# Rescheduling of the residual-seeding matmuls and the PT transposes inside the down projection of the last light expert turn

A Trainium2 kernel in raw Bass, reviewed for correctness before it was run.

## The reference

~~~python
import math
import jax
import jax.numpy as jnp
from jax import lax
import numpy as np
D_MODEL = 1024
BATCH = 1
SEQ = 256
DEPTH = 2
MEM_LEN = 256
POOL_WIDTH = D_MODEL // 2
POOL_GROUPS = 4
POOL_WINDOWS = (2, 4, 8, 16)
POOL_GROUP_IN = POOL_WIDTH // POOL_GROUPS
POOL_GROUP_OUT = D_MODEL // POOL_GROUPS
CONV_WIDTH = D_MODEL // 2
CONV_KERNEL = 31
IN_COLS = POOL_WIDTH + 2 * CONV_WIDTH + 2 * D_MODEL
N_XHEADS = 4
XHEAD_DIM = D_MODEL // N_XHEADS
D_FF = 2816
N_EXPERTS = 8
TOP_K = 2
N_DENSE = (DEPTH + 1) // 2
N_MOE = DEPTH // 2
EPS = 1e-6
kernel_name = "hybrid_pool_conformer_xattn_moe_trunk"
def rmsnorm(x, g):
    xf = x.astype(jnp.float32)
    y = xf * lax.rsqrt(jnp.mean(xf * xf, axis=-1, keepdims=True) + EPS)
    return (y * g.astype(jnp.float32)).astype(x.dtype)
def layernorm(x, g, b):
    xf = x.astype(jnp.float32)
    mu = jnp.mean(xf, axis=-1, keepdims=True)
    var = jnp.mean(jnp.square(xf - mu), axis=-1, keepdims=True)
    y = (xf - mu) * lax.rsqrt(var + EPS)
    return (y * g.astype(jnp.float32) + b.astype(jnp.float32)).astype(x.dtype)
def causal_multiscale_pool(u, w_pool, pool_scale):
    B, S, _ = u.shape
    ug = u.reshape(B, S, POOL_GROUPS, POOL_GROUP_IN).astype(jnp.float32)
    cs = jnp.cumsum(ug, axis=1)
    t = jnp.arange(1, S + 1, dtype=jnp.float32)
    outs = []
    for g, w in enumerate(POOL_WINDOWS):
        c = cs[:, :, g]
        lag = jnp.pad(c, ((0, 0), (w, 0), (0, 0)))[:, :S]
        cnt = jnp.minimum(t, float(w))[None, :, None]
        outs.append((c - lag) / cnt - ug[:, :, g])
    pooled = jnp.stack(outs, axis=2).astype(u.dtype)
    y = jnp.einsum('bsgc,gcd->bsgd', pooled, w_pool)
    return y.reshape(B, S, D_MODEL) * pool_scale
def conformer_conv(v, w_dw, b_dw, ln_g, ln_b, w_pw):
    a, b = jnp.split(v, 2, axis=-1)
    u = a * jax.nn.sigmoid(b)
    u = lax.conv_general_dilated(
        u, w_dw, window_strides=(1,), padding=[(CONV_KERNEL - 1, 0)],
        dimension_numbers=('NWC', 'WIO', 'NWC'),
        feature_group_count=CONV_WIDTH) + b_dw
    u = jax.nn.silu(layernorm(u, ln_g, ln_b))
    return u @ w_pw
def memory_cross_attention(h, m, w_q, w_kv, w_o):
    B, S, _ = h.shape
    M = m.shape[1]
    q = (h @ w_q).reshape(B, S, N_XHEADS, XHEAD_DIM)
    k, v = jnp.split(m @ w_kv, 2, axis=-1)
    k = k.reshape(B, M, N_XHEADS, XHEAD_DIM)
    v = v.reshape(B, M, N_XHEADS, XHEAD_DIM)
    s = jnp.einsum('bshd,bmhd->bhsm', q, k).astype(jnp.float32) * (XHEAD_DIM ** -0.5)
    p = jax.nn.softmax(s, axis=-1).astype(v.dtype)
    o = jnp.einsum('bhsm,bmhd->bshd', p, v).reshape(B, S, D_MODEL)
    return o @ w_o
def swiglu(h, w_gu, w_down):
    g, u = jnp.split(h @ w_gu, 2, axis=-1)
    return (jax.nn.silu(g) * u) @ w_down
def moe_swiglu(h, w_router, b_router, w_gu, w_down):
    B, S, D = h.shape
    tok = h.reshape(B * S, D)
    logits = tok.astype(jnp.float32) @ w_router.astype(jnp.float32) + b_router.astype(jnp.float32)
    top_v, top_i = lax.top_k(logits, TOP_K)
    gates = jax.nn.softmax(top_v, axis=-1)
    combine = jnp.sum(jax.nn.one_hot(top_i, N_EXPERTS, dtype=jnp.float32) * gates[..., None], axis=1)
    out = jnp.zeros((B * S, D), jnp.float32)
    for e in range(N_EXPERTS):
        out = out + combine[:, e:e + 1] * swiglu(tok, w_gu[e], w_down[e]).astype(jnp.float32)
    return out.reshape(B, S, D).astype(h.dtype)
def setup_inputs(seed: int = 0) -> dict:
    key = jax.random.key(seed)
    ks = iter(jax.random.split(key, 32))
    f32 = jnp.float32
    def w(shape, fan_in):
        return jax.random.normal(next(ks), shape, f32) * (fan_in ** -0.5)
    def gain(shape):
        return 1.0 + 0.01 * jax.random.normal(next(ks), shape, f32)
    def bias(shape):
        return 0.01 * jax.random.normal(next(ks), shape, f32)
    return {
        "x": jax.random.normal(next(ks), (BATCH, SEQ, D_MODEL), f32),
        "mem": jax.random.normal(next(ks), (BATCH, MEM_LEN, D_MODEL), f32),
        "g_mix": gain((DEPTH, D_MODEL)),
        "w_in": w((DEPTH, D_MODEL, IN_COLS), D_MODEL),
        "w_pool": w((DEPTH, POOL_GROUPS, POOL_GROUP_IN, POOL_GROUP_OUT), POOL_GROUP_IN),
        "pool_scale": 1.0 + 0.02 * jax.random.normal(next(ks), (DEPTH, D_MODEL), f32),
        "w_dw": w((DEPTH, CONV_KERNEL, 1, CONV_WIDTH), CONV_KERNEL),
        "b_dw": bias((DEPTH, CONV_WIDTH)),
        "conv_ln_g": gain((DEPTH, CONV_WIDTH)),
        "conv_ln_b": bias((DEPTH, CONV_WIDTH)),
        "w_conv_out": w((DEPTH, CONV_WIDTH, D_MODEL), CONV_WIDTH),
        "w_mix_out": w((DEPTH, D_MODEL, D_MODEL), D_MODEL),
        "g_xattn": gain((DEPTH, D_MODEL)),
        "g_mem": gain((DEPTH, D_MODEL)),
        "w_xq": w((DEPTH, D_MODEL, D_MODEL), D_MODEL),
        "w_xkv": w((DEPTH, D_MODEL, 2 * D_MODEL), D_MODEL),
        "w_xo": w((DEPTH, D_MODEL, D_MODEL), D_MODEL),
        "g_ffn": gain((DEPTH, D_MODEL)),
        "w_ffn_gu": w((N_DENSE, D_MODEL, 2 * D_FF), D_MODEL),
        "w_ffn_down": w((N_DENSE, D_FF, D_MODEL), D_FF),
        "w_router": w((N_MOE, D_MODEL, N_EXPERTS), D_MODEL),
        "b_router": bias((N_MOE, N_EXPERTS)),
        "w_moe_gu": w((N_MOE, N_EXPERTS, D_MODEL, 2 * D_FF), D_MODEL),
        "w_moe_down": w((N_MOE, N_EXPERTS, D_FF, D_MODEL), D_FF),
        "g_final": gain((D_MODEL,)),
    }
def reference(x, mem, g_mix, w_in, w_pool, pool_scale, w_dw, b_dw, conv_ln_g, conv_ln_b,
              w_conv_out, w_mix_out, g_xattn, g_mem, w_xq, w_xkv, w_xo, g_ffn,
              w_ffn_gu, w_ffn_down, w_router, b_router, w_moe_gu, w_moe_down, g_final):
    split_at = [POOL_WIDTH, POOL_WIDTH + 2 * CONV_WIDTH]
    for i in range(DEPTH):
        h = rmsnorm(x, g_mix[i])
        u_pool, v_conv, gate_logits = jnp.split(h @ w_in[i], split_at, axis=-1)
        gate_pool, gate_conv = jnp.split(jax.nn.sigmoid(gate_logits), 2, axis=-1)
        y_pool = causal_multiscale_pool(u_pool, w_pool[i], pool_scale[i])
        y_conv = conformer_conv(v_conv, w_dw[i], b_dw[i], conv_ln_g[i], conv_ln_b[i], w_conv_out[i])
        x = x + (gate_pool * y_pool + gate_conv * y_conv) @ w_mix_out[i]
        h = rmsnorm(x, g_xattn[i])
        m = rmsnorm(mem, g_mem[i])
        x = x + memory_cross_attention(h, m, w_xq[i], w_xkv[i], w_xo[i])
        h = rmsnorm(x, g_ffn[i])
        if i % 2 == 0:
            x = x + swiglu(h, w_ffn_gu[i // 2], w_ffn_down[i // 2])
        else:
            x = x + moe_swiglu(h, w_router[i // 2], b_router[i // 2], w_moe_gu[i // 2], w_moe_down[i // 2])
    return rmsnorm(x, g_final)
_drawn_inputs = setup_inputs
def setup_inputs(seed=0):
    import zlib
    import numpy as np
    out = dict(_drawn_inputs(seed))
    spreads = {}
    factors = {'g_mix': 3.067,
     'conv_ln_g': 6.317,
     'conv_ln_b': 4.026,
     'g_xattn': 8.0,
     'g_mem': 8.0,
     'g_final': 185.002,
     'g_ffn': 8.0,
     'b_router': 64.0}
    for name, (base, spread) in spreads.items():
        noise = np.random.default_rng([zlib.crc32(name.encode()), seed]).standard_normal(out[name].shape)
        drawn = base * np.exp(spread * noise) if base else spread * noise
        out[name] = jnp.asarray(drawn.astype(out[name].dtype))
    for name, factor in factors.items():
        out[name] = (out[name] * factor).astype(out[name].dtype)
    return out
~~~

## The kernel before

This version passed the check below.

Parts that the change does not touch are left out, as marked.

~~~python
import math
from contextlib import ExitStack
import concourse.bass as bass
from concourse import mybir
F32 = mybir.dt.float32
F32R = mybir.dt.float32r
I32 = mybir.dt.int32
ALU = mybir.AluOpType
ACT = mybir.ActivationFunctionType
X_AXIS = mybir.AxisListType.X
P = 128
EPS = 1e-6
UNIT = 2048
RING_A = 4
RING_M = 11
HL = 3
WARM = 7
WARM_UP = (11, 7)
HALF = P // 2
LIGHT = (1, 3, 5, 7)
LOOP_FROM = 6
SEGS = ((0, 512), (512, 512), (1024, 384))
TURN_T = {22: 1, 23: 2, 24: 3, 26: 4, 28: 5}
TURN_ROWS = {27: 0, 29: 1}
GATED_AT = (20, 21, 21, 22, 23, 24)
HT_AT = (21, 22, 24, 26, 28, 30)
ROWS_AT = (28, 30)
class BankPlan:
    def __init__(self):
        self.used = [0] * 8
        self.of = {}
        self.before = {}
        self.last = [None] * 8
    def add(self, label, bank):
        self.used[bank] += 1
        assert label not in self.of, label
        self.of[label] = (bank, self.used[bank])
        self.before[label], self.last[bank] = self.last[bank], label
def stream_plan(depth, n_blocks):
    units = []
# ... lines 41 to 70 left out
def trunk(nc, x, mem, g_mix, w_in, w_pool, pool_scale, w_dw, b_dw, conv_ln_g, conv_ln_b, w_conv_out,
          w_mix_out, g_xattn, g_mem, w_xq, w_xkv, w_xo, g_ffn, w_ffn_gu, w_ffn_down, w_router,
          b_router, w_moe_gu, w_moe_down, g_final, out):
    DEPTH, D = g_mix.shape
    S = x.shape[1]
    KC = D // P
    NT = S // P
    CW = w_dw.shape[3]
    CC = CW // P
    TAPS = w_dw.shape[1]
    PAD = TAPS - 1
    WINDOWS = (2, 4, 8, 16)
    PPAD = max(WINDOWS)
    NH = 4
    HD = D // NH
    FF = w_ffn_down.shape[1]
    FB = 256
    NB = FF // FB
    NE = w_moe_gu.shape[1]
    VROWS = 4 * DEPTH * KC + DEPTH * KC + 3 * DEPTH * CC
    assert (D, S, CW, DEPTH, NE) == (1024, 256, 512, 2, 8) and NB * FB == FF and VROWS <= P
    units = stream_plan(DEPTH, NB)
    NA = len(units)
    index = {u: n for n, u in enumerate(units)}
    NM = 3 * RING_M
    NS = len(SEGS)
    MP = -(-FF // 512)
    MWID = [min(512, FF - 512 * j) for j in range(MP)]
    LAP = [lap_parts(u, FF) for u in range(RING_M)]
    LAST_ROW = [LAP[u][-1][0] for u in range(RING_M)]
# ... lines 101 to 109 left out
    V_BANK, COUT_BANK, MIX_BANK = (6, 0), 2, (6, 4)
    XT_BANK = (4, 5, 6, 7, 0)
# ... lines 112 to 177 left out
    GATHER_BANK = (1, 6, 7, 4)
# ... lines 179 to 182 left out
    M_BANK = (0, 5, 2, 1, 6, 7)
    ROWS_BANK = (0, 1)
    SC_BANK = (0, 5, 2, 6)
    LIGHT_ROWS = (1, 4)
    LIGHT_G, LIGHT_U = M_BANK[0:NS], M_BANK[3:3 + NS]
# ... lines 188 to 194 left out
    with ExitStack() as ctx:
        def sb(name, shape, dt=F32):
            return ctx.enter_context(nc.sbuf_tensor(name, shape, dt))
        def sem(name):
            return ctx.enter_context(nc.semaphore(name))
        bank = [ctx.enter_context(nc.psum_tensor(f"bank{b}", [P, 512], F32)) for b in range(8)]
        bank_full = [sem(f"bank_full{b}") for b in range(8)]
        def share(*users):
            made = []
            for tensors in users:
                with ExitStack() as scope:
                    made += [scope.enter_context(nc.sbuf_tensor(n, s, d)) for n, s, d in tensors]
# ... lines 207 to 210 left out
        QKV = RING_A * UNIT
# ... lines 212 to 244 left out
        WL = sb("WL", [P, HL, UNIT], F32R)
# ... lines 246 to 259 left out
        XH, XF = share([("XH", [P, KC, S], F32R)], [("XF", [P, KC, S], F32)])
# ... lines 261 to 270 left out
        PM = sb("PM", [P, NT, P])
# ... lines 272 to 274 left out
        PT = PTf[:, 0:NT, P:2 * P]
# ... lines 276 to 297 left out
        SEL = chosen[:, :].bitcast(F32).rearrange("p (t e) -> p t e", t=NT)
# ... lines 299 to 303 left out
        KEY, CAP, SLOT, SPILL = LOG[:, 0], LOG[:, 1], L2[:, 0], L2[:, 1]
        ABOVE, FEW, OVER, FINAL = BEATEN[:, 0], BEATEN[:, 1], BEATS[:, 0], BEATS[:, 1]
# ... lines 306 to 316 left out
        xrows = nc.dram_tensor("xrows", [2 * NE * P, D], F32).ap()
# ... lines 318 to 325 left out
        GC = {"mix": 0, "xattn": DEPTH * KC, "mem": 2 * DEPTH * KC, "ffn": 3 * DEPTH * KC}
# ... lines 327 to 385 left out
        NEXT_AT = (3, 5)
        HOT_STEPS = 1 + 2 * NT
        LIGHT_DOWN_SEM = (8, 9, 10, 0, 1, 2, 3, 4, 5, 6, 7)
        LIGHT_DOWN_ROW = [None, 0, 1] + [(u * UNIT - 1) // FF for u in range(3, RING_M)]
        head_landed = sem("head_landed")
        DOWN_SEM = (0, 1, 2, 8, 3, 4, 5, 9, 6, 7, 10)
        turn_hot = sem("turn_one_hot")
        light_rows, PT_turned = sem("light_rows_turned"), sem("PT_turned")
        ROUTE_RANK, ROUTE_DIFF, ROUTE_COUNT, ROUTE_PICK, ROUTE_SORT = 9, 12, 13, 14, 24
        DISPATCH_STEPS = 41
        POOL_STEPS = 2 + 3 * CC
# ... lines 397 to 450 left out
        def light_through(stage, k, nth):
            last = k == (10 if stage == 2 else KC - 1)
            if last:
                return (light_y, nth + 1) if stage == 2 else (light_gu, nth * 2 * NS + stage * NS + NS)
            return light_used, nth * 24 + 7 * stage + k + 1
# ... lines 456 to 460 left out
        XN = {("mix", 0): 0, ("mem", 0): 1, ("mix", 1): 2, ("ffn", 1): 3}
        def xadd(L, stage, i):
            return 12 * L + {"mix": 0, "xo": 4, "ffn": 8}[stage] + i + 1
        def read(label):
# ... lines 465 to 478 left out
            L = r[0]
# ... lines 480 to 549 left out
        def light_cols(stage, c, w):
            tile, at = light_place(stage, c)
            last_tile, last = light_place(stage, c + w - 1)
            assert tile is last_tile and last == at + w - 1
            return tile[:, at:at + w]
        def light_unit(u):
# ... lines 556 to 719 left out
        LANDS = {"gu": 32}
# ... lines 721 to 890 left out
        def _(act):
# ... lines 892 to 908 left out
            BY_HALF = [(m, t) for m in range(2) for t in range(NT)]
            BY_TILE = [(m, t) for t in range(NT) for m in range(2)]
            def norm_hi(kind, L, pieces=range(4)):
                N = norm_id(kind, L)
# ... lines 913 to 919 left out
            def mix_hi(L, b):
                N = norm_id("mix", L)
# ... lines 922 to 975 left out
            for n, (kind, L, j) in enumerate(units):
# ... lines 977 to 1008 left out
                if (kind, L, j) in (("b", 0, 1), ("gu", 0, 5)):
                    ML = 0 if kind == "b" else 1
# ... lines 1011 to 1107 left out
                if (kind, L, j) == ("xo", 1, 3):
                    N = norm_id("ffn", 1)
# ... lines 1110 to 1157 left out
            def rows_hi(b, turn, rows_full, whole, half):
# ... lines 1159 to 1166 left out
                if whole:
                    a.activation(XH[:, 4 * b:4 * b + 4, 0:P], rows_T(b, turn), ACT.Copy).then_inc(g_hi, 1)
            def light_scalar(turn, nth, last=False):
                for j in range(NS):
                    act.wait_ge(light_gu, nth * 2 * NS + j + 1)
                    a.activation(light_sg(j), bank[LIGHT_G[j]][:, 0:SEGS[j][1]], ACT.Silu).then_inc(light_silu, 1)
                for j, (o, w) in enumerate(SEGS):
                    act.wait_ge(light_T, nth * NS + j + 1)
                    a.activation(hTf[:, o:o + w], bank[LIGHT_G[j]][:, 0:w], ACT.Copy).then_inc(light_hT, 1)
                if last:
                    act.wait_ge(PT_turned, 1)
                    a.activation(PT, bank[LIGHT_ROWS[0]][:, 0:S].rearrange("p (t s) -> p t s", t=NT),
# ... lines 1179 to 1183 left out
                a.activation(ysb[:, 0:512], bank[3][:, :], ACT.Copy).then_inc(y_out, 2)
                if last:
                    return
                act.wait_ge(y_out, upto(turn, 2, 4))
# ... lines 1188 to 1265 left out
        def _(dve):
# ... lines 1267 to 1290 left out
            def norm_lo(kind, L, pieces=range(4)):
                N = norm_id(kind, L)
# ... lines 1293 to 1300 left out
            def mix_lo(L, b):
                N = norm_id("mix", L)
# ... lines 1303 to 1400 left out
            for n, (kind, L, j) in enumerate(units):
# ... lines 1402 to 1431 left out
                if (kind, L, j) in (("pin", 0, 0), ("gu", 0, 5)):
                    ML = 0 if kind == "pin" else 1
# ... lines 1434 to 1514 left out
                if (kind, j) == ("q", 1):
                    N = norm_id("xattn", L)
# ... lines 1517 to 1710 left out
            def one_hot_next(turn, nth):
# ... lines 1712 to 1722 left out
                for t in range(NT):
                    v.scalar_tensor_tensor(PM[:, t, :], iota[:, :], turn_slot[:, NT + t:NT + t + 1], PM[:, t, :],
                                           ALU.is_equal, ALU.add).then_inc(turn_hot, 1)
            def light_vector(turn, nth, last=False):
                if last:
                    dve.wait_ge(dispatch, DISPATCH_STEPS)
                    for t in range(NT):
# ... lines 1730 to 1737 left out
                for j, (o, w) in enumerate(SEGS):
                    dve.wait_ge(light_silu, nth * NS + j + 1)
                    dve.wait_ge(light_gu, nth * 2 * NS + NS + j + 1)
                    v.tensor_tensor(light_sg(j), light_sg(j), bank[LIGHT_U[j]][:, 0:w], ALU.mult).then_inc(light_h, 1)
                if not last:
                    for b in range(2):
                        rows_lo(b, turn, True, False)
# ... lines 1745 to 1794 left out
            N = norm_id("final", 0)
# ... lines 1796 to 1818 left out
        def _(pe):
# ... lines 1820 to 1878 left out
            def other_vectors():
# ... lines 1880 to 1883 left out
                R = TAPS * CC
# ... lines 1885 to 2112 left out
                        q_part(L, 2, 1, range(KC))
                    elif j == 3:
                        q_part(L, 3, 0, range(KC))
                        score(L, 2)
                        q_part(L, 3, 1, range(KC))
                        prob_T(L, 0)
                        prob_T(L, 1)
                        score(L, 3)
                        pe.wait_ge(v_lo, L + 1)
                        weigh(L, 0)
                        prob_T(L, 2)
                        weigh(L, 1)
                        prob_T(L, 3)
                        weigh(L, 2)
                        weigh(L, 3)
                elif kind == "xo":
                    token_major(n, kind, L, j, XH, XL, j < 2 and (lambda k: (o_lo, 4 * L + k // 2 + 1)),
                                router=(L, j) == (1, 3))
                    if (L, j) == (1, 2):
                        for i in range(2):
                            ps = claim(("xT", i))
                            for t in range(NT):
                                pe.wait_ge(x_add, xadd(1, "xo", t))
                                for c in range(2):
                                    kk = 2 * i + c
                                    ins = te.transpose(ps[:, c * S + t * P:c * S + t * P + P],
                                                       xs[:, t, kk * P:kk * P + P], ident[:, :])
                            done(ins, ("xT", i))
                    if (L, j) == (0, 2):
                        x_T("ffn", L, "xo", 0)
                elif kind == "gu":
                    b = j // 2
                    wh, wl = split(n)
                    wh = wh.rearrange("p (k n) -> p k n", k=4)
                    wl = wl.rearrange("p (k n) -> p k n", k=4)
                    for t in range(NT):
                        label = ("gu", L, b, t)
                        ps = claim(label) if j % 2 == 0 else bk(label)
                        ts = slice(t * P, t * P + P)
                        for k in range(4):
                            kk = 4 * (j % 2) + k
                            if b == 0 and t == 0:
                                pe.wait_ge(ht_lo, 4 * norm_id("ffn", L) + kk // 2 + 1)
                            ins = mm3(ps[:, :], XH[:, kk, ts], XL[:, kk, ts], wh[:, k, :], wl[:, k, :],
                                      kk == 0, kk == KC - 1)
                        if j % 2:
                            done(ins, label)
                        if j == 0 and t == 0:
                            x_T("ffn", L, "xo", 1)
                    if j % 2 == 0:
                        ins.then_inc(unit_used, 1)
                elif kind == "down":
                    def last_hT():
                        label = ("hT", L, NB - 1)
                        ps = claim(label)
                        for t in range(NT):
                            pe.wait_ge(h_ready, 2 * (NB - 1) + t + 1)
                            for c in range(2):
                                ins = te.transpose(ps[:, c * S + t * P:c * S + t * P + P], hh[:, t, c * P:c * P + P],
                                                   ident[:, :])
                        done(ins, label)
                    pe.wait_ge(hT_lo, j + 1)
                    wh, wl = split(n)
                    wh = wh.rearrange("p (k n) -> p k n", k=2)
                    wl = wl.rearrange("p (k n) -> p k n", k=2)
                    for t in range(NT):
                        if t and j == NB - 2:
                            last_hT()
                        if t and j == NB - 1:
                            pe.wait_ge(hT_lo, NB + 1)
                        for m in range(2):
                            label = ("ffn", L, m, t)
                            ps = claim(label) if j == 0 else bk(label)
                            for k in range(2):
                                ts = slice(t * P, t * P + P)
                                ms = slice(m * 512, m * 512 + 512)
                                ins = mm3(ps[:, :], hTh[:, k, ts], hTl[:, k, ts], wh[:, k, ms], wl[:, k, ms],
                                          j == 0 and k == 0, j == NB - 1 and k == 1)
                            if j == NB - 1:
                                done(ins, label)
                    if j < NB - 1:
                        ins.then_inc(unit_used, 1)
                hb = 0 if (kind, j) == ("gu", 2) else j + 1 if (kind == "down" and j < NB - 2) else None
                if hb is not None:
                    label = ("hT", L, hb)
                    ps = claim(label)
                    for t in range(NT):
                        pe.wait_ge(h_ready, 2 * hb + t + 1)
                        for c in range(2):
                            ins = te.transpose(ps[:, c * S + t * P:c * S + t * P + P], hh[:, t, c * P:c * P + P],
                                               ident[:, :])
                    done(ins, label)
            logits(0, range(4, KC))
            pe.wait_ge(x_add, xadd(1, "xo", 3))
            late_xT(3, 1, (4, 5))
            late_xT(4, 1, (6, 7))
            logits(1, (2, 3))
            pe.wait_ge(xT_late, 2)
            logits(1, (4, 5))
            pe.wait_ge(xT_late, 3)
            done(logits(1, (6, 7)), ("logits",))
            fill(WARM)
            pe.wait_ge(c_count, 2)
            pe.wait_ge(sel_ready, 3)
            ps = claim(("rank",))
            te.matmul(ps[:, 0:2 * NE], upper_r[:, :], chosen[:, :], start=True, stop=False, skip_group_check=True)
            done(te.matmul(ps[:, NE:2 * NE], ones_r[:, :], chosen[:, 0:NE], start=False, stop=True,
                           skip_group_check=True), ("rank",))
            ps = claim(("count",))
            te.matmul(ps[:, 0:NE], ones_r[:, :], chosen[:, 0:NE], start=True, stop=False)
            done(te.matmul(ps[:, 0:NE], ones_r[:, :], chosen[:, NE:2 * NE], start=False, stop=True), ("count",))
            fill(2)
            def gather(b):
                ps = claim(("gather", b))
                for t in range(NT):
                    pe.wait_ge(PM0_ready, t + 1)
                    for c in range(2):
                        kk = 2 * b + c
                        ins = te.matmul(ps[:, c * 2 * P:c * 2 * P + P], xs[:, t, kk * P:kk * P + P], PM[:, t, :],
                                        start=(t, c) == (0, 0), stop=(t, c) == (NT - 1, 1), skip_group_check=True)
                done(ins, ("gather", b))
            for b in range(4):
                gather(b)
            def claim_m(label, turn):
                prev = per.before[label]
                back = prev is None
                prev = prev or per.last[per.of[label][0]]
                if back and isinstance(turn, int) and turn == 0:
                    pe.wait_ge(*read(plan.last[per.of[label][0]]))
                else:
                    pe.wait_ge(*mread(prev, back, turn))
                return mbk(label)
            def done_m(ins, label):
                ins.then_inc(bank_full[per.of[label][0]], 1)
            def rows_m(b, turn, ps, halves=False):
                if isinstance(turn, int) and turn == 0:
                    pe.wait_ge(first_rows, 16)
                else:
                    pe.wait_ge(xg_in, turn // 2 * 16 if halves else upto(turn, 16, -16 * (LOOP_FROM // 2)))
                rows = ysb if halves else xg
                for c in range(2 if halves else 4):
                    n = (2 if halves else 4) * b + c
                    ins = te.transpose(ps[:, c * P:c * P + P], rows[:, n * P:n * P + P], ident[:, :])
                return ins
            def gather_next(b, chunks, nth):
                pe.wait_ge(turn_hot, HOT_STEPS * (nth + 1))
                for c in chunks:
                    kk = 4 * b + c
                    for t in range(NT):
                        ins = te.matmul(bank[LIGHT_ROWS[b]][:, c * P:c * P + P], xn[:, t, kk * P:kk * P + P], PM[:, t, :],
                                        start=(c, t) == (0, 0), stop=(c, t) == (3, NT - 1), skip_group_check=True)
                return ins
            def light_tensor(turn, nth, last=False):
                def both(outs, lefts, rights, start, stop, shared=False):
                    for r in range(2):
                        ins = te.matmul(outs[r * HALF:r * HALF + HALF], lefts, rights[r], start=start, stop=stop,
                                        skip_group_check=shared)
                    return ins
                for stage, banks in enumerate((LIGHT_G, LIGHT_U)):
                    for r in range(KC):
                        if stage == 0 and r in (0, 2):
                            pe.wait_ge(g_lo, upto(turn, 2, 3 + r // 2))
                        if r == 0:
                            pe.wait_ge(slot_landed if stage else spare_landed, 16 * nth + 16)
                        pe.wait_ge(*light_row_in(stage, r, turn, nth))
                        for j, a0, w in light_pieces(stage, r):
                            f, end = SEGS[j][0] + a0, a0 + w == SEGS[j][1]
                            ins = both(bank[banks[j]][:, a0:a0 + w], XF[:, r, P:P + HALF],
                                       [light_cols(stage, r * FF + h * (FF // 2) + f, w) for h in range(2)],
                                       r == 0 and a0 == 0, r == KC - 1, True)
                            if r == KC - 1 and end:
                                ins.then_inc(light_gu, 1)
                        if r < KC - 1:
                            ins.then_inc(light_used, 1)
                for j, (o, w) in enumerate(SEGS):
                    pe.wait_ge(light_h, nth * NS + j + 1)
                    for c in range(w // P):
                        f = c // 2 * 2 * P
                        cols = light_sg(j)[:, f + c % 2:f + 2 * P:2] if 4 * j + c < 10 else light_sg(j)[:, f:f + P]
                        ins = te.transpose(bank[LIGHT_G[j]][:, c * P:c * P + P], cols, ident[:, :])
                    ins.then_inc(light_T, 1)
                pe.wait_ge(y_out, upto(turn, 2, 2))
                for u in range(11):
                    if u in (0, 2, 4):
                        pe.wait_ge(light_hT, nth * NS + u // 2 + 1)
                    pe.wait_ge(*light_down_in(u, turn, nth))
                    w = light_unit(u)
                    for k in range(2):
                        if (u, k) == (10, 1):
                            pe.wait_ge(last_half, 16 * nth + 16)
                        o = (2 * (u % 5) + k) * P + u // 5 * HALF if u < 10 else 10 * P + k * HALF
                        ins = both(bank[3], hTf[:, o:o + HALF],
                                   (w[:, k * 1024:k * 1024 + 512], w[:, k * 1024 + 512:k * 1024 + 1024]),
                                   (u, k) == (0, 0), (u, k) == (10, 1))
                    ins.then_inc(light_y if u == 10 else light_used, 1)
                    if u in NEXT_AT and not last:
                        half = NEXT_AT.index(u)
                        ins = gather_next(0, range(2 * half, 2 * half + 2), nth)
                        if half:
                            ins.then_inc(light_rows, 1)
                    if u in (1, 3, 5, 7) and last:
                        if u == 1:
                            pe.wait_ge(early_add, 4 * NT)
                        r = (u - 1) // 2
                        m, t = divmod(r, 2)
                        if r != 2:
                            te.matmul(bank[SC_BANK[r]][:, :], ident[:, :], xs[:, t, m * 512:m * 512 + 512], start=True,
                                      stop=False)
                    if u == 6 and last:
                        pe.wait_ge(PM_ready, 1)
                        for t in range(NT):
                            ins = te.transpose(bank[LIGHT_ROWS[0]][:, t * P:t * P + P], PM[:, t, :], ident[:, :])
                        ins.then_inc(PT_turned, 1)
                if not last:
                    gather_next(1, range(4), nth).then_inc(light_rows, 1)
            def keep_clock(turn, count):
                pe.wait_ge(g_lo, upto(turn, 2, 3))
                ps = claim_m(("g", MP - 1), turn)
                for i in range(count):
                    te.matmul(ps[:, :], XH[:, 0, 0:P], XH[:, 0:4, 0:P], start=True, stop=True)
            def turn_tensor(turn, first=False):
                def hT_m(j):
                    pe.wait_ge(h_ready, heavy(turn, MP, 2 * NB + j + 1))
                    ps = claim_m(("hT", j), turn)
                    for c in range(MWID[j] // P):
                        f = c // 2 * 2 * P
                        ins = te.transpose(ps[:, c * P:c * P + P], heavy_sg(j)[:, f + c % 2:f + 2 * P:2], ident[:, :])
                    done_m(ins, ("hT", j))
                if not first:
                    keep_clock(turn, 8)
                for i in range(NM):
                    lap, u = divmod(i, RING_M)
                    if lap == 2 and u % 2 == 0:
                        pe.wait_ge(hT_lo, heavy(turn, MP, NB + 1 + u // 2 + 1))
                    halves = i == 0 and not first
                    if halves:
                        pe.wait_ge(lo_half, heavy(turn, 1, 1))
                    else:
                        pe.wait_ge(lo_ready, heavy(turn, NM, NA + i + 1))
                    wh, wl = WH[:, (NA + i) % HL, :], WL[:, (NA + i) % HL, :]
                    if lap < 2:
                        kind = "gu"[lap]
                        for r, j, o, f, w in LAP[u]:
                            if halves and o == 1024:
                                pe.wait_ge(lo_ready, heavy(turn, NM, NA + 1))
                            if r == 0:
                                claim_m((kind, j), turn)
                            if lap == 0 and (j, f) == (0, 0) and (r % 2 == 0 if first else r in (0, 4)):
                                pe.wait_ge(g_lo, r // 2 + 1 if first else upto(turn, 2, 3 + r // 4))
                            ins = mm3(mbk((kind, j))[:, f:f + w], XH[:, r, 0:P], XL[:, r, 0:P], wh[:, o:o + w],
                                      wl[:, o:o + w], r == 0, r == KC - 1 and f + w == MWID[j])
                            if r == KC - 1 and f + w == MWID[j]:
                                done_m(ins, (kind, j))
                            if (kind, r, j, f + w) == ("u", KC - 1, MP - 2, 512):
                                hT_m(0)
                        if u < RING_M - 1:
                            ins.then_inc(unit_used, 1)
                        continue
                    wh = wh.rearrange("p (k n) -> p k n", k=2)
                    wl = wl.rearrange("p (k n) -> p k n", k=2)
                    opens, final = u == 0, u == RING_M - 1
                    for m in range(2):
                        ps = claim_m(("y", m), turn) if opens else bank[3 + m]
                        ms = slice(m * 512, m * 512 + 512)
                        for k in range(2):
                            ks = slice((u % 4 * 2 + k) * P, (u % 4 * 2 + k) * P + P)
                            ins = mm3(ps[:, :], hThm[:, ks], hTlm[:, ks], wh[:, k, ms], wl[:, k, ms],
                                      opens and k == 0, final and k == 1)
                        if final:
                            done_m(ins, ("y", m))
                    if not final:
                        ins.then_inc(unit_used, 1)
                    if i in TURN_T:
                        hT_m(TURN_T[i])
                    if i in TURN_ROWS:
                        b = TURN_ROWS[i]
                        done_m(rows_m(b, turn, claim_m(("rowsT", b), turn), isinstance(turn, int)), ("rowsT", b))
            turn_tensor(0, True)
            for turn in range(1, LOOP_FROM):
                if turn in LIGHT:
                    light_tensor(turn, LIGHT.index(turn))
                else:
                    turn_tensor(turn)
            pe.wait_ge(nit_ready, 1)
            n = pe.value_load(n_it[0:1, 0:1], min_val=NE - 1, max_val=2 * NE - 1)
            with pe.Fori(LOOP_FROM, n) as it:
                turn_tensor(it)
            light_tensor(n, LIGHT.index(NE - 1), True)
            pe.wait_ge(PT_ready, 1)
            pe.wait_ge(y_out, upto(n, 2, 4))
            for r in (0, 2, 1, 3):
                m, t = divmod(r, 2)
                rows_at = slice(m * HALF, m * HALF + HALF)
                te.matmul(bank[SC_BANK[r]][:, :], PT[rows_at, t, :], ysb[rows_at, 0:512], start=r == 2, stop=True
                          ).then_inc(scatter_done, 1)
_INS = ["x", "mem", "g_mix", "w_in", "w_pool", "pool_scale", "w_dw", "b_dw", "conv_ln_g", "conv_ln_b",
        "w_conv_out", "w_mix_out", "g_xattn", "g_mem", "w_xq", "w_xkv", "w_xo", "g_ffn", "w_ffn_gu",
        "w_ffn_down", "w_router", "b_router", "w_moe_gu", "w_moe_down", "g_final"]
def kernel(**inputs):
    import numpy as np
    import concourse.bacc as bacc
    from concourse.bass_utils import run_bass_kernel_spmd
    nc = bacc.Bacc("TRN2", target_bir_lowering=False, num_devices=1)
    arrays, args = {}, []
    for name in _INS:
        a = np.ascontiguousarray(inputs[name])
        arrays[f"in_{name}"] = a
        args.append(nc.dram_tensor(f"in_{name}", a.shape, mybir.dt.from_np(a.dtype), kind="ExternalInput").ap())
    out = nc.dram_tensor("out", inputs["x"].shape, F32, kind="ExternalOutput").ap()
    trunk(nc, *args, out)
    r = run_bass_kernel_spmd(nc, [arrays], core_ids=[0])
    return r.results[0]["out"]
~~~

## The change

In the last light expert turn the tensor engine loads the residual `xs` into the scatter banks through identity matmuls and transposes `PM`, interleaved with the eleven down-projection units. The change issues this side work earlier: one scatter bank after each of units 0, 1 and 3, and the `PM` transposes after unit 4. With that work finished sooner, the later units run without interruption, `PT` is copied out earlier, and the tail after the last unit has less left to wait for.

~~~diff
--- before.py
+++ after.py
@@ -2309,17 +2309,17 @@
                         half = NEXT_AT.index(u)
                         ins = gather_next(0, range(2 * half, 2 * half + 2), nth)
                         if half:
                             ins.then_inc(light_rows, 1)
-                    if u in (1, 3, 5, 7) and last:
-                        if u == 1:
+                    if u < 4 and last:
+                        if u == 0:
                             pe.wait_ge(early_add, 4 * NT)
-                        r = (u - 1) // 2
+                        r = u
                         m, t = divmod(r, 2)
                         if r != 2:
                             te.matmul(bank[SC_BANK[r]][:, :], ident[:, :], xs[:, t, m * 512:m * 512 + 512], start=True,
                                       stop=False)
-                    if u == 6 and last:
+                    if u == 4 and last:
                         pe.wait_ge(PM_ready, 1)
                         for t in range(NT):
                             ins = te.transpose(bank[LIGHT_ROWS[0]][:, t * P:t * P + P], PM[:, t, :], ident[:, :])
                         ins.then_inc(PT_turned, 1)
~~~

## The check

The check is the build for the chip, then a run in the instruction-level simulator with its race detector on. The run must end, and the outputs must be finite and agree with the reference within bounds. The ways it can end:

A. it passes
B. a data race: two accesses to the same memory (SBUF, PSUM or DRAM) that nothing orders, a PSUM bank conflict among them
C. a semaphore race: a wait that different increments can meet, or an increment or clear that is not ordered with a wait and can change what the wait sees
D. deadlock or hang: instructions wait on each other for ever, whether the build finds the cycle, the simulator stops, or the run times out
E. NaN or inf turns up in an output or on the way
F. wrong values: finite, but they differ from the reference by more than the check allows
G. a read of memory that was never written or still holds another tile's data, or an access out of bounds
H. the build refuses the kernel: no space, an operand or instruction that the hardware rules do not allow, or a check of the builder such as low-precision accumulation
I. the chip stops the program with an error

## The review, before the run

The change only moves tensor-engine work within `light_tensor(..., last=True)`. The question is whether each moved write still comes after the last reader of its bank.

**Banks.** `M_BANK = (0, 5, 2, 1, 6, 7)` and NS = 3. So `LIGHT_G` is (0, 5, 2), `LIGHT_U` is (1, 6, 7), and `SC_BANK = (0, 5, 2, 6)`. Three of the four scatter banks are the G banks. By the time the down units start, the G banks hold the transposed hidden activations. ScalarE drains them with `a.activation(hTf[:, o:o + w], bank[LIGHT_G[j]][:, 0:w], ACT.Copy).then_inc(light_hT, 1)`.

**Waits on that drain.** The last turn has nth = `LIGHT.index(7)` = 3. The PE line `if u in (0, 2, 4): pe.wait_ge(light_hT, nth * NS + u // 2 + 1)` waits for 10 at u=0, 11 at u=2 and 12 at u=4. Copy j raises the count to 10 + j, so bank 5 (j=1) is free only at 11.

**Seeds, old and new.**
- r=0, bank 0: was after u=1, now after u=0. `light_hT` >= 10 is waited at u=0 in both, so it is safe.
- r=1, bank 5: was after u=3, behind the wait for 11 at u=2. It now runs after u=1, where the PE has waited only for 10. The wait for 11 comes one unit later.
- r=2, bank 2: skipped by `if r != 2`. Its final matmul opens with `start=r == 2`, unchanged.
- r=3, bank 6 = `LIGHT_U[1]`: its reader is the DVE multiply, and all three `light_h` values were waited before the down units. It is safe at u=3.

So the identity matmul with `start=True` over all 512 columns of bank 5 can be issued while ScalarE still reads bank 5 for segment 1.

**Other edges that might order that pair.**
- Units 0 and 1 read `hTf` columns 0 to 511 only (`o = (2 * (u % 5) + k) * P`), which is segment 0. They need nothing from copy 1.
- `light_T` orders PE before ACT, the wrong direction.
- `y_out` with `upto(turn, 2, 2)` is waited before u=0 and belongs to earlier output work.
- `light_down_in(1, ...)` waits for weights. By `LIGHT_DOWN_ROW` their buffer is freed in the gate/up stage, before the transposes.
- `early_add` counts additions into `xs`. Its producer is not shown, and it would help only if it were itself ordered after ACT's copy 1. Its name and count (4·NT = 8) suggest residual additions, which have no reason to wait on that copy.

Copy 1 may well finish first in simulated time, since PE runs eight down matmuls and a 512-column seed in between. That is timing, not ordering. The Trainium skill's PSUM page says two engines on one bank and quadrant at once collide, and that the bank must be guarded by a semaphore.

**PT transposes at u=4.** They write bank 1 = `LIGHT_U[0]`, whose DVE reader is covered by `light_h`. ACT waits `PT_turned` only after its three copies, and the PE has already passed `light_hT` >= 12 at u=4, so no cycle is visible. `PM_ready` is still waited.

**`early_add` at u=0.** Unit 0's `light_used` increment precedes the wait. Moving it one unit earlier would deadlock only if the additions needed unit 1's increment, which is unlikely.

**Counts.** `light_used`, `light_y`, `PT_turned` and `scatter_done` keep their numbers of increments.

**Values and reads.** Operands, shapes, dtypes and start/stop flags are unchanged. Each seed still precedes its `start=False` scatter matmul. Bank 3 is not touched by the moved work.

Least trusted place: `r = u` at u=1, writing `bank[SC_BANK[1]]` (bank 5) ahead of the second `light_hT` wait.

Chances: A 9%, B 83%, C 1%, D 3%, E 0.5%, F 2%, G 0.5%, H 0.5%, I 0.5%.

Forecast: B.

## The result

The version failed with a data race.

~~~text
PsumBankConflict: PSUM bank conflict (core 0): PE WRITE(bank5) and the earlier Activation READ(bank5) both use PSUM bank 5, partitions 0-31, and nothing orders them: the earlier instruction is Activation instruction #630 and engine PE is only synchronized with Activation instructions through #629. Two engines may not access one 2048-byte PSUM bank within the same 32-partition quadrant at the same time, reads included and whether or not their bytes overlap (here partitions 0-127 on Activation and 0-127 on PE): the bank is one single-ported RAM per partition and the hardware does not arbitrate. On trn2 the NEFF runs to completion and NRT reports TRAINIUM_NC_ERROR_TYPE_PSUM_COLLISION (NRT_EXEC_COMPLETED_WITH_ERR, code 1004), a colliding read can return corrupted data and a colliding Activation or DVE write is mostly dropped; measured for every pairing of a PE write, an Activation read or write and a DVE read or write in one block, clean across quadrants and across banks. Order the two with a semaphore wait, or put them on different banks. (neuron-cc's scheduler fences such pairs, in a pass concourse does not run; Tile serializes the accesses to each PSUM bank.)
Prior Instruction I-3661 : ACT Activation wait:S[light_hT_turned]>=11 out=[dt.float32@hTf_set+512:[[2048, 128], [1, 512]]] in=[dt.float32@bank5_set:[[512, 128], [1, 512]], 0, 1, 0] func=ActivationFunctionType.Copy  update:S[light_hT_ready]++1
Current Instruction I-13585 :  PE Matmult out=[dt.float32@bank5_set:[[512, 128], [1, 512]]] in=[dt.float32@xs_set+1024:[[2048, 128], [1, 512]], dt.float32@ident_set:[[128, 128], [1, 128]]] start_tensor_calc=True stop_tensor_calc=False tile_size=(128, 128) tile_position=(0, 0) 
~~~

## The repair

A later version passed the same check. Against the failing version:

~~~diff
--- before.py
+++ after.py
@@ -2304,24 +2304,25 @@
                         ins = both(bank[3], hTf[:, o:o + HALF],
                                    (w[:, k * 1024:k * 1024 + 512], w[:, k * 1024 + 512:k * 1024 + 1024]),
                                    (u, k) == (0, 0), (u, k) == (10, 1))
                     ins.then_inc(light_y if u == 10 else light_used, 1)
                     if u in NEXT_AT and not last:
                         half = NEXT_AT.index(u)
                         ins = gather_next(0, range(2 * half, 2 * half + 2), nth)
                         if half:
                             ins.then_inc(light_rows, 1)
-                    if u < 4 and last:
-                        if u == 0:
+                    if u in (1, 2, 3) and last:
+                        if u == 1:
                             pe.wait_ge(early_add, 4 * NT)
-                        r = u
+                            pe.wait_ge(light_hT, nth * NS + NS)
+                        r = (0, 1, 3)[u - 1]
                         m, t = divmod(r, 2)
-                        if r != 2:
+                        if True:
                             te.matmul(bank[SC_BANK[r]][:, :], ident[:, :], xs[:, t, m * 512:m * 512 + 512], start=True,
                                       stop=False)
                     if u == 4 and last:
                         pe.wait_ge(PM_ready, 1)
                         for t in range(NT):
                             ins = te.transpose(bank[LIGHT_ROWS[0]][:, t * P:t * P + P], PM[:, t, :], ident[:, :])
                         ins.then_inc(PT_turned, 1)
                 if not last:
                     gather_next(1, range(4), nth).then_inc(light_rows, 1)
~~~

## Why

The fault is the pairing of `if u < 4 and last:` with `r = u`. It places the residual seed of bank 5 ahead of the semaphore wait that protects that bank.

`M_BANK = (0, 5, 2, 1, 6, 7)` gives `LIGHT_G` = (0, 5, 2), and `SC_BANK = (0, 5, 2, 6)` uses those banks again. After the transposes, the Activation engine drains each G bank with `a.activation(hTf[:, o:o + w], bank[LIGHT_G[j]][:, 0:w], ACT.Copy).then_inc(light_hT, 1)`. The only PE waits on that drain in `light_tensor` are `if u in (0, 2, 4): pe.wait_ge(light_hT, nth * NS + u // 2 + 1)`.

In the last light turn nth is 3 and NS is 3. The waits are therefore 10 before unit 0, 11 before unit 2 and 12 before unit 4. Copy j raises the count to 10 + j, so only a count of 11 or more shows that bank 5 has been read.

In the failing version the PE order is:
1. wait for 10, unit 0, wait for `early_add`, seed r=0 into bank 0;
2. unit 1, seed r=1 into bank 5;
3. wait for 11, unit 2.

The write to bank 5 in step 2 comes before the wait in step 3. Before the change, r=1 was issued after unit 3 and so behind that wait.

The message fits on each point. The earlier instruction carries `wait:S[light_hT_turned]>=11`, which is `nth * NS + j + 1` for j=1. It reads `bank5_set` into `hTf_set+512`, the start of segment 1. The PE instruction reads `xs_set+1024`, and `divmod(1, 2)` gives m=0, t=1, which is that offset. The message also says PE is synchronized with Activation only through #629, one before #630. That #629 is copy 0 is an inference from the loop order; the message does not name it. Since the PE had already waited for `early_add`, the message also shows that this wait supplied no order after copy 1.

Two parts of the repair each supply the missing order.
- `if u in (1, 2, 3) and last:` with `r = (0, 1, 3)[u - 1]` puts r=1 after unit 2, behind the existing wait for 11.
- `pe.wait_ge(light_hT, nth * NS + NS)` waits for 12 before any seed, so all three copies are done.

By the code, either one alone would order this pair: the slot shift with no new wait, or a wait for 11 ahead of the r=1 seed in the failing version. Neither was run alone. Both are real ordering and cure the fault; they do not merely quiet the check. The wait cannot create a cycle with the copies through `light_T`, because the PE has already issued those increments before the down units.

The other lines have no part in the cure. `if True:` replaces `if r != 2:`, but r no longer takes the value 2, so nothing changes. Moving `early_add` back to u=1 restores its former place at the same value. The `u == 4` block for the `PM` transposes is unchanged by the repair, and that version passed with it, so the earlier transposes were not at fault.

The evidence does not show whether the two accesses overlapped in simulated time. The check rests on missing order and says nothing about that.

## On a chip

By the Trainium skill's PSUM page, a TensorE write and a ScalarE read of one bank and quadrant at the same time raise PSUM_COLLISION (status 1004) and mostly return wrong data to the reader, here segment 1 of `hTf`. That harm needs the two to overlap in time, and by the code unit 0, the bank 0 seed and unit 1 stand between the wait for 10 and the bank 5 write, so it may occur seldom or never. Should the copy start only after the seed, there is no collision, but by the code it would read residual values in place of the activations. No chip run is shown.

## The review in hindsight

The review was right in letter, bank and instruction pair. The deciding step was to list the values of the existing waits, "for 10 at u=0, 11 at u=2 and 12 at u=4", set them beside "Copy j raises the count to 10 + j", and place each moved seed among them. That left r=1 after u=1 with only 10 behind it.

It then looked for another edge that could order the pair. It dismissed `light_T` as pointing the wrong way and `y_out` as earlier work. It kept `early_add` open because its producer is left out above, and judged it unlikely to help. The tool message closed that point: PE had passed `early_add` and was still synchronized only through #629.

It also cleared the other moved work, namely banks 0 and 6 and the transposes into bank 1. The later passing version agrees for the transposes, which it keeps after unit 4, and for the seed of bank 6, which it keeps after unit 3. Bank 0 right after unit 0 was not run in a passing version.

## What to carry to other kernels

When work is moved earlier in an engine's stream, list the waits it used to stand behind and check which of them it has jumped over. A wait placed for one consumer, here the `hTf` reads of unit 2, may also be the only guard for reusing the PSUM bank it drained. For each moved PSUM write, name the last access to the bank by each other engine and the exact semaphore count that access produces, then look for a wait for at least that count earlier in the writer's own stream. Likely timing does not count as order.
